# A change to a kernel

A Trainium2 kernel in raw Bass. Each change is traced through the code before it is run; then its result is given, and at the end why.

## The inputs

From the reference program:

~~~python
D_MODEL = 1024
BATCH = 1
SEQ = 256
DEPTH = 1
DEC_BATCH = 8
DEC_SEQ = 8
PAST_LEN = 2048
PAGE_SIZE = 128
W_LRU = D_MODEL
N_LRU_BLOCKS = 8
LRU_BLOCK = W_LRU // N_LRU_BLOCKS
CONV_WIDTH = 4
LRU_C = 8.0
RWKV_HEAD = 64
N_RWKV_HEADS = D_MODEL // RWKV_HEAD
W_RWKV = N_RWKV_HEADS * RWKV_HEAD
LORA_W = 64
LORA_A = 64
LORA_G = 160
RWKV_COLS = 3 * W_RWKV + LORA_W + LORA_A + LORA_G
GN_EPS = 64e-5
IN_COLS = 2 * W_LRU + RWKV_COLS + 2 * D_MODEL
N_GROUPS = 4
EXPERTS_PER_GROUP = 8
N_EXPERTS = N_GROUPS * EXPERTS_PER_GROUP
D_EXPERT = 256
TOP_K_INNER = 2
NORM_EPS = 1e-6
kernel_name = 'hawk_rwkv7_hier_moe_step'
~~~

The reference program's inputs, by name, type and shape:

~~~text
x_prompt: float32 [1, 256, 1024]
x_sample: float32 [8, 8, 1024]
state_conv: float32 [1, 8, 3, 1024]
state_lru: float32 [1, 8, 1024]
state_shift: float32 [1, 8, 3360]
state_wkv: float32 [1, 8, 16, 64, 64]
norm1: float32 [1, 1024]
w_in: float32 [1, 1024, 7456]
conv_w: float32 [1, 4, 1024]
conv_b: float32 [1, 1024]
lru_wx: float32 [1, 8, 128, 128]
lru_bx: float32 [1, 1024]
lru_wa: float32 [1, 8, 128, 128]
lru_ba: float32 [1, 1024]
lru_a_param: float32 [1, 1024]
rwkv_mu: float32 [1, 3360]
rwkv_w0: float32 [1, 1024]
rwkv_w2: float32 [1, 64, 1024]
rwkv_a0: float32 [1, 1024]
rwkv_a2: float32 [1, 64, 1024]
rwkv_g2: float32 [1, 160, 1024]
rwkv_k_k: float32 [1, 1024]
rwkv_k_a: float32 [1, 1024]
rwkv_r_k: float32 [1, 16, 64]
rwkv_ln_w: float32 [1, 1024]
rwkv_ln_b: float32 [1, 1024]
w_out: float32 [1, 1024, 1024]
norm2: float32 [1, 1024]
router_group: float32 [1, 1024, 4]
router_group_b: float32 [1, 4]
router_expert: float32 [1, 1024, 32]
router_expert_b: float32 [1, 32]
exp_gate: float32 [1, 32, 1024, 256]
exp_up: float32 [1, 32, 1024, 256]
exp_down: float32 [1, 32, 256, 1024]
final_norm: float32 [1024]
~~~

## The kernel

This version passes the check below. Parts that the changes do not touch are left out, as marked.

~~~python
from contextlib import ExitStack
import concourse.bass as bass
from concourse import mybir
F32 = mybir.dt.float32
I32 = mybir.dt.int32
U32 = mybir.dt.uint32
ALU = mybir.AluOpType
ACT = mybir.ActivationFunctionType
AX = mybir.AxisListType
P = 128
D = 1024
KC = D // P
NPROMPT = 256
NB, TB = 8, 8
NSAMPLE = NB * TB
N = NPROMPT + NSAMPLE
TILES = [(0, 128), (128, 128), (256, 64)]
HEAD = 64
PAIRS = 8
CH = 64
NCH = NPROMPT // CH
RWKV = 3 * D + 64 + 64 + 160
NMU = 27
GN_EPS = 64e-5
EPS = 1e-6
E_M05 = 0.6065306597126334
NG, NE_G, NE, DE = 4, 8, 32, 256
CAP = 64
NOV = (2 * N) // (CAP + 1)
ROWS = (NE + NOV) * CAP
COL = {"lx": 0, "ly": D, "r": 2 * D, "k": 3 * D, "v": 4 * D, "gl": 2 * D + RWKV, "gr": 3 * D + RWKV}
NEXT = ("zw", "r", "za", "k", "v", "ss", "lx")
TURN = [("ly", "a"), ("bon", "a"), ("zw", "a"), ("za", "a"), ("r", "a"), ("k", "a"), ("v", "a"), ("gl", "a"),
        ("gx", "a"), ("ga", "a"), ("ss", "d"), ("g", "d"), ("gr", "a"), ("mean", "d"), ("lx", "a"), ("var", "a")]
class Products:
    def __init__(self, order, before):
        self.names, self.engines = [n for n, _ in order], [e for _, e in order]
        self.order, self.before = order, [x[1] for x in before]
    def bank(self, name):
        return (len(self.before) + self.names.index(name)) % 2
    def made(self, i, name):
        return i * len(TURN) + (len(self.before) + self.names.index(name) + 1)
    def taken(self, i, j):
        e = self.engines[j]
        return e, i * sum(x == e for _, x in TURN) + (self.before.count(e) + self.engines[:j + 1].count(e))
AHEAD = Products([(n, dict(TURN)[n]) for n in ("r", "zw", "za", "k", "v", "ss", "lx")], [])
FULL = Products(TURN, AHEAD.order)
LAST = Products([x for x in TURN if x[0] not in NEXT], AHEAD.order)
VEC = {"conv_w": 0, "conv_b": 32, "lru_bx": 40, "lru_ba": 48, "a_param": 56, "w0": 64, "a0": 72,
       "k_k": 80, "k_a": 88, "r_k": 96, "ln_w": 104, "ln_b": 112, "norm1": 120}
CONST = {}
# ... lines 52 to 57 left out
NCONST = _at
NFIRST = CONST["blk"][0]
def make_consts():
# ... lines 61 to 64 left out
    def put(name, a):
        c[:a.shape[0], CONST[name][0]:CONST[name][0] + a.shape[1]] = a
    put("ident", (r == q) * 1.0)
    put("blk", (r // HEAD == q // HEAD) * 1.0)
    put("blkmean", (r // HEAD == q // HEAD) / HEAD)
    r6, q6 = r % CH, q[:, :CH]
    put("maskp", np.concatenate([r6 < q6, r6 <= q6], 1) * 1.0)
    same6 = r6 // TB == q6 // TB
    put("masks", np.concatenate([same6 & (r6 < q6), same6 & (r6 <= q6)], 1) * 1.0)
    lev = []
    for k in range(6):
        m = 1 << k
        lev.append((r6 // (2 * m) == q6 // (2 * m)) & (r6 // m % 2 == 1) & (q6 // m % 2 == 0))
    put("lev", np.concatenate(lev, 1) * 1.0)
    t = np.arange(N)
    start = np.where(t < NPROMPT, t % CH == 0, t % TB == 0)
    put("m0", np.tile(1.0 - start, (P, 1)))
    put("m1", np.tile(start * 1.0, (P, 1)))
    put("tri", (r < q) * 1.0)
    put("ones", np.ones((P, P)))
    put("bm", (r6 // TB == np.arange(8)[None]) * 1.0)
    put("i64", (r6 == q6) * 1.0)
    put("e64", np.tile(np.arange(NE) * CAP, (P, 1)))
    put("g4", np.tile(NG - np.arange(NG), (P, 1)))
    put("g8", np.tile(NE_G - np.arange(NE_G), (P, 1)))
    put("j9", np.tile(np.arange(NOV), (P, 1)))
    put("misc", np.tile([[-0.5 * E_M05, GN_EPS, EPS, 1.0]], (P, 1)))
# ... lines 92 to 94 left out
    def __init__(self, eng, sem, i=0, per=0, before=0):
        self.eng, self.sem, self.base, self.n = eng, sem, (i * per + before if per else 0), 0
    def go(self, ins):
        ins.then_inc(self.sem, 1)
        self.n += 1
    def wait(self):
        self.eng.wait_ge(self.sem, self.base + self.n)
    def step(self, ins):
        self.go(ins)
        self.wait()
DVE_AHEAD = 30
DVE_LRU, DVE_TAIL = 4, 5
DVE_PER = 53
def hawk_rwkv7_moe(nc, a, o):
    ctx = ExitStack()
    with ctx:
        def sb(name, shape, dt=F32):
            return ctx.enter_context(nc.sbuf_tensor(name, shape, dt))
        sems = {}
        def S(name):
            if name not in sems:
                sems[name] = ctx.enter_context(nc.semaphore("s_" + name))
            return sems[name]
        bank = [ctx.enter_context(nc.psum_tensor(f"bank{j}", [P, 512], F32)) for j in range(8)]
        consts = sb("consts_sb", [P, NCONST])
        def C(name):
            return consts[:, CONST[name][0]:CONST[name][1]]
        ident, blk = C("ident"), C("blk")
        lev = C("lev").rearrange("p (k t) -> p k t", k=6)
# ... lines 124 to 128 left out
        half = sb("half", [P, 32])
# ... lines 130 to 133 left out
        w2a2 = sb("w2a2", [P, P])
# ... lines 135 to 149 left out
        def part(*shape):
            n = 1
            for x in shape:
                n *= x
            v = wkv[:, at[0]:at[0] + n]
            at[0] += n
            names = "abcd"[:len(shape)]
            return v.rearrange(f"p ({' '.join(names)}) -> p {' '.join(names)}", **dict(zip(names, shape))) if len(shape) > 1 else v
# ... lines 158 to 172 left out
        am = scratch[:, 0:1280].rearrange("p (u e x c) -> p u e x c", u=5, e=2, x=2)
        Y, Yd = part(5, CH), part(4, 2, CH)
        X, W, AK = part(5, CH), part(5, CH), part(5, CH)
        TM = part(960)
        UV = part(10, HEAD)
        Sst = part(NCH, P)
        bk = vecs[:, 13 * N:15 * N].rearrange("p (u x c) -> p u x c", u=5, x=2)
        def chunks(ap):
            return ap.rearrange("p (u c) -> p u c", c=CH)
        def BK(u, e):
            j, h = u // 2, u % 2
            c = 768 + HEAD * e if u == 4 else 384 * j + 128 * e + HEAD * h
            return TM[:, c:c + HEAD]
        def TA(u):
            c = 896 if u == 4 else 384 * (u // 2) + 256 + HEAD * (u % 2)
            return TM[:, c:c + HEAD]
        def UVs(u, e):
            return 8 + e if u == 4 else 4 * (u // 2) + 2 * e + u % 2
        def at64(e):
            return slice(64 * e, 64 * e + 64)
        def place(u, e):
            return (at64(e), slice(256, N)) if u == 4 else (at64(u % 2), slice(CH * (2 * (u // 2) + e), CH * (2 * (u // 2) + e) + CH))
# ... lines 195 to 230 left out
        OH = [sb("OH1", [P, 3, NG, NE_G]), sb("OH2", [P, 3, NG, NE_G])]
# ... lines 232 to 242 left out
        xn2d = nc.dram_tensor("xn2d", (N, D), F32, kind="Internal").ap()
        tab = nc.dram_tensor("tab", (ROWS, 1), F32, kind="Internal").ap()
        ybuf = nc.dram_tensor("ybuf", (ROWS, D), F32, kind="Internal").ap()
# ... lines 246 to 248 left out
        def vcol(name, i, j=0):
            return vT[:, bass.ds(i + (VEC[name] + j), 1)]
        def tpbank(L, name):
            return bank[L.bank(name)][:, 0:N]
        def tp_ready(eng, L, i, name):
            eng.wait_ge(S("tp"), L.made(i, name))
        def taken(eng, L, i, name):
            e, n = L.taken(i, L.names.index(name))
            eng.wait_ge(S("taken_" + e), n)
        def seq(ap, at, pad, a0, a1):
            return ap[:, at:at + NB * (pad + TB)].rearrange("p (b t) -> p b t", b=NB)[:, :, a0:a1]
        def s88(ap):
            return ap.rearrange("p (b t) -> p b t", b=NB)
        w_in = a["w_in"][0].rearrange("(k p) n -> p k n", p=P)
        @block.sync
        def _(sp):
            for t in range(2):
                sp.dma_start(xt[:, t, :], a["x_prompt"][0, t * P:t * P + P, :]).then_inc(S("x_in"), 16)
            sp.dma_start(xt[0:64, 2, :], a["x_sample"].rearrange("b t d -> (b t) d")).then_inc(S("x_in"), 16)
            sp.dma_start(shrows, a["state_shift"][0]).then_inc(S("st_in"), 16)
            sp.dma_start(strows[0:24, :], a["state_conv"].rearrange("o b j d -> (o b j) d")).then_inc(S("st_in"), 16)
            sp.dma_start(strows[24:32, :], a["state_lru"][0]).then_inc(S("st_in"), 16)
            sp.dma_start(wbuf["lx"][:], w_in[:, :, 5 * D:5 * D + 128]).then_inc(S("w_lx"), 16)
            sp.dma_start(wbuf["ly"][:], w_in[:, :, 5 * D + 128:5 * D + 256]).then_inc(S("w_ly"), 16)
            sp.dma_start(wbuf["gl"][:, :, 0:32], w_in[:, :, 5 * D + 256:5 * D + 288]).then_inc(S("w_gl"), 16)
            sp.dma_start(consts[:, NFIRST:], a["consts"][:, NFIRST:]).then_inc(S("const_in"), 16)
            small = ((w2a2[0:64, :], a["rwkv_w2"][0]), (w2a2[64:128, :], a["rwkv_a2"][0]))
            lora = ((g2a[:], a["rwkv_g2"][0, 0:128]), (g2b[:], a["rwkv_g2"][0, 128:160]))
            heads = a["state_wkv"][0].rearrange("(b x) (q h) v k -> h x v b q k", h=2, x=2)
            def next_loads(i, p):
                if i is not None:
                    free(i, "lx")
                for n in ("r", "k", "v", "lx"):
                    src = w_in[:, :, bass.ds(p * P + COL[n], P)]
                    if i is None and n == "lx":
                        sp.wait_ge(S("pre_mm"), 3)
                    sp.dma_start(wbuf[n][:], src).then_inc(S("w_" + n), 16)
                for dst, src in small:
                    sp.dma_start(dst, src[:, bass.ds(p * P, P)]).then_inc(S("w2a2_in"), 16)
            def free(i, n):
                if isinstance(i, int) and i == 0:
                    sp.wait_ge(S("tp"), AHEAD.made(0, n))
                else:
                    sp.wait_ge(S("tp"), FULL.made(i + -1, n))
            def own_loads(i, first):
                for n in ["ly", "gl", "gr"]:
                    src = w_in[:, :, bass.ds(i * P + COL[n], P)]
                    if not first:
                        sp.wait_ge(S("tp"), FULL.made(i + -1, n))
                    sp.dma_start(wbuf[n][:], src).then_inc(S("w_" + n), 16)
                    if n == "ly":
                        if not first:
                            sp.wait_ge(S("s0t"), i)
                        for h in range(2):
                            for x in range(2):
                                src = heads[h, x, :, :, bass.ds(i, 1), :].rearrange("v b q k -> v b (q k)")
                                sp.dma_start(s0raw[at64(x), :, HEAD * h:HEAD * h + HEAD], src).then_inc(S("s0_in"), 16)
                for j, name in enumerate(("lru_wx", "lru_wa")):
                    src = a[name][0].rearrange("n d e -> d n e")[:, bass.ds(i, 1), :].rearrange("d n e -> d (n e)")
                    sp.dma_start(wxa[:, j, :], src).then_inc(S("wxa_in"), 16)
                for dst, src in lora:
                    src = src[:, bass.ds(i * P, P)]
                    sp.dma_start(dst, src).then_inc(S("g2_in"), 16)
            next_loads(None, 0)
            own_loads(0, True)
# ... lines 314 to 325 left out
            sp.dma_start(x1[0:64, 2, :], a["x_sample"].rearrange("b t d -> (b t) d")).then_inc(S("x1_in"), 16)
            sp.dma_start(norm2b, a["norm2"].broadcast_to([P, D])).then_inc(S("x1_in"), 16)
            def gu_src(name, e):
                return a[name][0].rearrange("e (p k) f -> p e (k f)", k=KC)[:, bass.ds(e, 1), :].rearrange("p e x -> p (e x)")
            def dn_src(e):
                return a["exp_down"][0].rearrange("e (j p) d -> p e j d", p=P)[:, bass.ds(e, 1)].rearrange("p e j d -> p (e j) d")
            def weights(j, e, sem, before=None):
                if before is not None:
                    sp.wait_ge(S("gu"), before)
                for g, name in enumerate(("exp_gate", "exp_up")):
                    sp.dma_start(wgu[j][:, g].rearrange("p k f -> p (k f)"), gu_src(name, e)).then_inc(S(sem), 16)
                if before is not None:
                    sp.wait_ge(S("dn"), before)
                sp.dma_start(wdn[j], dn_src(e)).then_inc(S(sem), 16)
# ... lines 340 to 356 left out
            sp.wait_ge(S("fin0"), 1)
            sp.dma_start(fnb, a["final_norm"].rearrange("(a d) -> a d", a=1).broadcast_to([P, D])).then_inc(S("fn_in"), 16)
            for t in range(2):
                sp.wait_ge(S("y_fin"), t + 1)
# ... lines 361 to 388 left out
            def gather(j, e, sem):
                pool.indirect_dma_start(xg[j], None, xn2d, bass.IndirectOffsetOnAxis(ap=e, axis=0)).then_inc(S(sem), 16)
# ... lines 391 to 399 left out
            def carry(cell):
                nc.gpsimd.tensor_tensor(ovf[0:1, cell:cell + 1], misc[0:1, 0:1], misc[0:1, 0:1], ALU.add).then_inc(S("o_idx"), 1)
# ... lines 402 to 418 left out
        def _(pe):
# ... lines 420 to 447 left out
            def room(L, i, name):
                j = L.names.index(name) - 2
                if j < 0 and L is not AHEAD:
                    L, i = (AHEAD, 0) if isinstance(i, int) and i == 0 else (FULL, i + -1)
                    j += len(L.names)
                if j >= 0:
                    e, n = L.taken(i, j)
                    pe.wait_ge(S("taken_" + e), n)
            def proj(L, i, name, p, k0=0, k1=KC, needs=None):
                if k0 == 0:
                    room(L, i, name)
                    pe.wait_ge(S("w_" + name), p * 16 + (32 if name in ("lx", "ly", "gl") else 16))
                for k in range(k0, k1):
                    if needs and k == k1 - 1:
                        needs()
                    q = mm(tpbank(L, name), wbuf[name][:, k, :], xnT[:, k, :], start=(k == 0), stop=(k == KC - 1))
                if k1 == KC:
                    q.then_inc(S("tp"), 1)
            def single(L, i, name, lhsT, rhs):
                room(L, i, name)
                mm(tpbank(L, name), lhsT, rhs, start=True, stop=True).then_inc(S("tp"), 1)
            def zw(L, i, p):
                pe.wait_ge(S("lw"), 1)
                pe.wait_ge(S("w2a2_in"), p * 32 + 32)
                single(L, i, "zw", w2a2[0:64, :], lw[0:64, 0, :])
            def za(L, i):
                single(L, i, "za", w2a2[64:128, :], lw[64:128, 0, :])
            def ss(L, i, p):
                pe.wait_ge(S("kk2"), p + 1)
                single(L, i, "ss", blk, kk2[:])
            def turned(out, top, x, unit):
                return mm(out, x, unit, start=True, stop=True) if top else tr(out, x, unit)
            def turn(i, first, last):
                L = LAST if last else FULL
# ... lines 482 to 485 left out
                def own(u, part):
                    e = 1 if part else 0
                    b = bank[2 + u % 2] if u < 4 else bank[7 if e else 4]
                    rows, cols = place(u, e)
                    c, n = 256 * (u // 2) + 128 * e if u < 4 else 0, cols.start // CH
                    if part == 0:
                        return mm(b[:, c:c + 128], bk[rows, n].rearrange("p x c -> p (x c)"), ar[rows, 0:2, cols], start=True, stop=True)
                    x = part - 1
                    return mm(b[at64(1 - x), c:c + 128], bk[rows, n, x], ar[rows, 0:2, cols], start=True, stop=True)
                for j in range(2):
                    for part in range(3):
                        for u in (2 * j, 2 * j + 1):
                            q = own(u, part)
                            if j == 1 and part == 2:
                                q.then_inc(S("big"), 1)
                for part in range(3):
                    q = own(4, part)
                q.then_inc(S("big"), 1)
                pe.wait_ge(S("rkk"), i + 1)
                single(L, i, "bon", blk, rkk[:])
                for j in range(2):
                    b, c0 = bank[5 + j], 128 * j
                    if not last:
                        if j == 0:
                            zw(L, i, i + 1)
                        else:
                            za(L, i)
                    for e in range(2):
                        cols = slice(c0 + CH * e, c0 + CH * e + CH)
                        turned(b[at64(e), 128 * e:128 * e + 128], e, bk[:, 2 * j + e, 0], ident)
                        turned(b[at64(1 - e), 128 * e:128 * e + 128], 1 - e, bk[:, 2 * j + e, 1], ident)
                        turned(b[at64(1 - e), 384:512], 1 - e, vm[:, cols], ident)
                    tr(b[:, 256:384], ar[:, 0, c0:c0 + 128], ident).then_inc(S("tm_ps"), 1)
                pe.wait_ge(S("am"), i * 3 + 3)
                for h in range(2):
                    unit = ident[:, at64(h)]
                    mm(bank[7][at64(h), 64 * h:64 * h + 64], bk[:, 4, 0], unit, start=True, stop=True)
                    mm(bank[7][at64(1 - h), 64 * h:64 * h + 64], bk[:, 4, 1], unit, start=True, stop=True)
                    mm(bank[7][at64(h), 128:192], ar[:, 0, 256:N], unit, start=True, stop=True)
# ... lines 525 to 528 left out
                    q = tr(bank[4][:, 128 * b:128 * b + 128], s0raw[:, b, :], ident)
                q.then_inc(S("s0t"), 1)
                def ahead(n, half, needs):
                    if n == "gl":
                        proj(L, i, n, i, 4 * half, 4 * half + 4, needs)
                    elif not last:
                        proj(L, i, n, i + 1, 4 * half, 4 * half + 4, needs)
                    else:
                        needs()
                def w_needs(k):
                    pe.wait_ge(S("lvX"), i * 5 + k)
                def x_needs(k):
                    pe.wait_ge(S("lvW"), i * 6 + k + 1)
                    if k < 5:
                        pe.wait_ge(S("lvY"), i * 6 + k)
                def level_w(k):
                    for u in range(5 if k < 3 else 4):
                        for e in range(2):
                            q = mm(bank[2][at64(e), 64 * u:64 * u + 64], am[at64(e), u, e, 0, :], X[at64(e), u, :] if k else C("i64")[at64(e), :],
                                   start=True, stop=True)
                    q.then_inc(S("lvA"), 1)
                def level_x(k):
                    for u in range(5 if k < 3 else 4):
                        for e in range(2):
                            q = mm(bank[3][at64(e), 64 * u:64 * u + 64], Y[at64(e), u, :], W[at64(e), u, :], start=True, stop=True)
                    q.then_inc(S("lvB"), 1)
                def akv_needs():
                    pe.wait_ge(S("tm"), i * 3 + 3)
                    w_needs(1)
                level_w(0)
                ahead("r", 0, akv_needs)
                for u in range(5):
                    for e in range(2):
                        q = mm(bank[5][at64(e), 64 * u:64 * u + 64], am[at64(1 - e), u, e, 0, :], UV[at64(1 - e), UVs(u, e), :],
                               start=True, stop=True)
                q.then_inc(S("akv"), 1)
                for k, n in ((1, "r"), (2, "k"), (3, "v"), (4, "gl")):
                    if k > 1:
                        ahead(n, 0, lambda: w_needs(k))
                    level_w(k)
                    ahead(n, 1, lambda: x_needs(k))
                    level_x(k)
# ... lines 571 to 581 left out
                mm(tpbank(L, "g"), g2a[:], lw[:, 1, :], start=True, stop=False)
                mm(tpbank(L, "g"), g2b[:], lw[0:32, 2, :], start=False, stop=True).then_inc(S("tp"), 1)
                for u in range(4):
                    for e in range(2):
                        q = mm(bank[3][at64(e), 64 * u:64 * u + 64], W[at64(e), u, :], Y[at64(e), u, :], start=True, stop=True)
                q.then_inc(S("lvB"), 1)
                room(L, i, "gr")
                pe.wait_ge(S("w_gr"), i * 16 + 16)
                def gate(k0, needs=None):
                    for k in range(k0, k0 + 2):
                        if needs and k == k0 + 1:
                            needs()
                        q = mm(tpbank(L, "gr"), wbuf["gr"][:, k, :], xnT[:, k, :], start=(k == 0), stop=(k == KC - 1))
                    if k0 == KC - 2:
                        q.then_inc(S("tp"), 1)
                def u_needs():
                    pe.wait_ge(S("akv_c"), i + 1)
                    pe.wait_ge(S("lvY"), i * 6 + 6)
                gate(0, u_needs)
                for u in range(5):
# ... lines 602 to 650 left out
                def lx(k0, k1):
                    for k in range(k0, k1):
                        q = mm(tpbank(L, "lx"), wbuf["lx"][:, k, :], xnT[:, k, :], start=(k == 0), stop=(k == KC - 1))
                    return q
# ... lines 655 to 674 left out
            def sample(b, i):
                for h in range(2):
                    c = slice(64 * h, 64 * h + 64)
                    q = mm(bank[7][c, 16 * b:16 * b + 16], s0T[c, b, :], ar[c, 1:3, 256 + TB * b:256 + TB * b + TB],
                           start=False, stop=True, skip_group_check=True)
                return q
# ... lines 681 to 706 left out
            def x2(t):
                n = TILES[t][1]
                pe.wait_ge(S("xn2"), t + 1)
                for j in range(2):
                    if t:
                        pe.wait_ge(S("xn2T"), 2 * t + j - 1)
                    for c in range(4):
                        d = (4 * j + c) * P
                        q = tr(bank[0 if j else 7][:, c * P:c * P + n], xn2[0:n, t, d:d + P], ident[0:n, 0:n])
                    q.then_inc(S("x2T_ps"), 1)
# ... lines 717 to 755 left out
            def T(b, src):
                for k in range(KC):
                    q = tr(b[:, CAP * k:CAP * k + CAP], src[:, k:D:KC], ident[0:CAP, 0:CAP])
                return q
            def GU(b, xT, w):
                for k in range(KC):
                    for f in range(2):
                        q = mm(b[64 * f:64 * f + 64, 0:256], xT[:, k, :], w[:, :, k, 128 * f:128 * f + 128],
                               start=(k == 0), stop=(k == KC - 1))
                return q
            def DN(b, w):
                for j in range(2):
                    for d in range(2):
                        q = mm(b[64 * d:64 * d + 64, :], hT[:, 64 * j:64 * j + 64], w[:, j, 512 * d:512 * d + 512],
                               start=(j == 0), stop=(j == 1))
                return q
# ... lines 772 to 820 left out
        def _(act):
            A = nc.scalar.activation
            act.dma_start(consts[:, 0:NFIRST], a["consts"][:, 0:NFIRST]).then_inc(S("first_in"), 16)
            for name, key in (("norm1", "norm1"), ("conv_w", "conv_w"), ("conv_b", "conv_b"), ("lru_bx", "lru_bx"),
# ... lines 825 to 832 left out
                else:
                    src = src.rearrange("o (c p) -> (o c) p", p=P)
                act.dma_start(vrows[VEC[name]:VEC[name] + n, :], src).then_inc(S("vec_in"), 16)
            act.wait_ge(S("zeroed"), 1)
            act.dma_start(murows[0:26, :], a["rwkv_mu"][0, 0:26 * P].rearrange("(c p) -> c p", p=P)).then_inc(S("st_in"), 16)
# ... lines 838 to 844 left out
            for t, (_, n) in enumerate(TILES):
                A(rowst[0:n, 3 + t:4 + t], rowst[0:n, t:t + 1], ACT.Sqrt, bias=misc[0:n, 2:3], scale=1.0 / D).then_inc(S("rms"), 1)
            act.wait_ge(S("vecc"), 1)
            A(lst[:, 0, :], vT[:, VEC["a_param"]:VEC["a_param"] + 8], ACT.Abs).then_inc(S("lsa"), 1)
            act.wait_ge(S("lsa"), 1)
            A(lst[:, 1, :], lst[:, 0, :], ACT.Exp, scale=-1.0).then_inc(S("lsa"), 1)
            act.wait_ge(S("lsa"), 2)
            A(lst[:, 2, :], lst[:, 1, :], ACT.Ln, bias=misc[:, 3:4]).then_inc(S("lsa"), 1)
            for j, (n, w) in enumerate((("r", 128), ("k", 128), ("v", 32))):
                act.wait_ge(S("pre_mm"), j + 1)
# ... lines 855 to 859 left out
            A(lw[:, 1, :], lw[:, 1, :], ACT.Tanh, scale=0.5)
            A(lw[0:32, 2, :], lw[0:32, 2, :], ACT.Tanh, scale=0.5).then_inc(S("lwt"), 1)
            def evac_pad(L, i, name, buf, pad):
                tp_ready(act, L, i, name)
                A(buf[:, pad:pad + 256], tpbank(L, name)[:, 0:256], ACT.Copy)
                A(seq(buf, pad + 256, pad, pad, pad + TB), s88(tpbank(L, name)[:, 256:N]), ACT.Copy).then_inc(S("taken_a"), 1)
            def evac_mix(L, i, p, n):
                act.wait_ge(S("mixed"), p * 3 + (1 + "rkv".index(n)))
                evac_pad(L, i, n, pad1[n], 1)
            def decay(L, i, p):
                if L is AHEAD:
                    tp_ready(act, L, i, "zw")
                    act.wait_ge(S("dve_pre"), 11)
                    A(tw[:], tpbank(L, "zw"), ACT.Tanh, bias=half[:, bass.ds(p, 1)], scale=0.5).then_inc(S("taken_a"), 1)
                taken(act, L, i, "zw")
                if L is not AHEAD:
                    act.wait_ge(S("ops"), i + 1)
                A(dec[:], tw[:], ACT.Exp, bias=misc[:, 0:1], scale=-0.5 * E_M05).then_inc(S("dec"), 1)
            def rate(L, i, p):
                tp_ready(act, L, i, "za")
                A(ta[:], tpbank(L, "za"), ACT.Tanh, bias=half[:, bass.ds(p + 8, 1)], scale=0.5).then_inc(S("taken_a"), 1)
            def key(p):
                act.wait_ge(S("mixed"), p * 3 + 5)
                A(kk2[:], km[:], ACT.Square, scale=vT[:, bass.ds(p + VEC["k_k"], 1)]).then_inc(S("kk2"), 1)
            def norm(L, i):
                taken(act, L, i, "ss")
                A(nrm[:], nrm[:], ACT.Sqrt).then_inc(S("nrm"), 1)
            def turn(i, first, last):
                L = LAST if last else FULL
                if not first:
                    act.wait_ge(S("supd"), i)
                tp_ready(act, L, i, "ly")
                A(ysq[:], tpbank(L, "ly"), ACT.Square)
                A(ysb[:], tpbank(L, "ly"), ACT.Copy).then_inc(S("taken_a"), 1)
                tp_ready(act, L, i, "bon")
                A(kk2[:], tpbank(L, "bon"), ACT.Copy).then_inc(S("taken_a"), 1)
                for j in range(2):
                    if not last:
                        if j == 0:
                            tp_ready(act, L, i, "zw")
                            A(tw[:], tpbank(L, "zw"), ACT.Tanh, bias=half[:, bass.ds(i + 1, 1)], scale=0.5).then_inc(S("taken_a"), 1)
                        else:
                            rate(L, i, i + 1)
                    b = bank[5 + j]
                    act.wait_ge(S("tm_ps"), i * 3 + (j + 1))
                    A(TM[:, 384 * j:384 * j + 384], b[:, 0:384], ACT.Copy)
                    for e in range(2):
                        q = A(UV[at64(1 - e), 4 * j + 2 * e:4 * j + 2 * e + 2, :],
                              b[at64(1 - e), 384:512].rearrange("p (h v) -> p h v", h=2), ACT.Copy)
                    q.then_inc(S("tm"), 1)
                act.wait_ge(S("tm_ps"), i * 3 + 3)
                A(TM[:, 768:960], bank[7][:, 0:192], ACT.Copy)
                for h in range(2):
                    q = A(UV[at64(1 - h), 8 + h, :], bank[7][at64(1 - h), 192:256], ACT.Copy)
                q.then_inc(S("tm"), 1)
# ... lines 915 to 920 left out
                act.wait_ge(S("u_gelu"), i + 1)
                A(tu[:], tu[:], ACT.Tanh, scale=0.7978845608028654).then_inc(S("tu"), 1)
                if not last:
                    evac_mix(L, i, i + 1, "r")
# ... lines 925 to 927 left out
                tp_ready(act, L, i, "gl")
                A(tgl[:], tpbank(L, "gl"), ACT.Tanh, scale=0.5).then_inc(S("taken_a"), 1)
                tp_ready(act, L, i, "gx")
                A(tgx[:], tpbank(L, "gx"), ACT.Tanh, bias=half[:, bass.ds(i + 16, 1)], scale=0.5).then_inc(S("taken_a"), 1)
                tp_ready(act, L, i, "ga")
                A(tga[:], tpbank(L, "ga"), ACT.Tanh, bias=half[:, bass.ds(i + 24, 1)], scale=0.5).then_inc(S("taken_a"), 1)
                taken(act, L, i, "ga")
                A(la[:], tga[:], ACT.Exp, bias=ls4[:, bass.ds(i, 1)], scale=ls4[:, bass.ds(i, 1)])
                A(lth[:], tga[:], ACT.Tanh, bias=ls4[:, bass.ds(i, 1)], scale=ls4[:, bass.ds(i, 1)]).then_inc(S("la"), 1)
                def u_copy(c):
                    j, e = c // 2, c % 2
                    act.wait_ge(S("u_ps"), i * NCH + c + 1)
                    A(UV[at64(e), 4 * j + 2 * e:4 * j + 2 * e + 2, :],
                      bank[6][at64(e), 128 * j:128 * j + 128].rearrange("p (h v) -> p h v", h=2), ACT.Copy).then_inc(S("uv"), 1)
# ... lines 942 to 956 left out
                tp_ready(act, L, i, "gr")
                A(tgr[:], tpbank(L, "gr"), ACT.Tanh, scale=0.5).then_inc(S("taken_a"), 1)
                act.wait_ge(S("m2"), i + 1)
                A(lm[:], lm[:], ACT.Sqrt).then_inc(S("lm"), 1)
# ... lines 961 to 972 left out
                tp_ready(act, L, i, "var")
                A(gns[:], tpbank(L, "var"), ACT.Sqrt, bias=misc[:, 1:2]).then_inc(S("taken_a"), 1)
                A(warm[:], misc[:, 3:4], ACT.Tanh)
                act.wait_ge(S("sout"), i + 1)
# ... lines 977 to 994 left out
            def root(t, k, ready):
                n = TILES[t][1]
                act.wait_ge(S(ready), t + 1)
                A(xn2[0:n, t, :], x1[0:n, t, :], ACT.Square, accum_out=rowst[0:n, t:t + 1]).then_inc(S("sumsq"), 1)
                act.wait_ge(S("sumsq"), 3 * k + t + 1)
                A(rowst[0:n, 3 + t:4 + t], rowst[0:n, t:t + 1], ACT.Sqrt, bias=misc[0:n, 2:3], scale=1.0 / D).then_inc(S("rms"), 1)
            def cols(t):
                t0, n = TILES[t]
                for j in range(2):
                    act.wait_ge(S("x2T_ps"), 2 * t + j + 1)
                    A(xn2T[:, 4 * j:4 * j + 4, t0:t0 + n],
                      bank[0 if j else 7][:].rearrange("p (c t) -> p c t", c=4)[:, :, 0:n], ACT.Copy).then_inc(S("xn2T"), 1)
                act.dma_start(xn2d[t0:t0 + n, :], xn2[0:n, t, :]).then_inc(S("xn2d"), 16)
# ... lines 1008 to 1036 left out
            def yout(e, b):
                for d in range(2):
                    act.dma_start(yrows[:, bass.ds(e, 1), 512 * d:512 * d + 512].rearrange("s e d -> s (e d)"),
                                  ye[64 * d:64 * d + 64, b, :]).then_inc(S(f"y_out{b}"), 16)
            def xcols(b):
                A(xgT[:, b], bank[b][:].rearrange("p (k s) -> p k s", k=KC), ACT.Copy).then_inc(S("gT"), 1)
# ... lines 1043 to 1084 left out
        def _(dve):
            TT, TS, STT, CP = nc.vector.tensor_tensor, nc.vector.tensor_scalar, nc.vector.scalar_tensor_tensor, nc.vector.tensor_copy
            MS = nc.vector.memset
            MUL, ADD, SUB, MAX, MIN = ALU.mult, ALU.add, ALU.subtract, ALU.max, ALU.min
# ... lines 1089 to 1143 left out
            def mixed(ch, L, i, p, n, out):
                taken(dve, L, i, n)
                mix(ch, pad1[n], P, p + 8 * "rkv".index(n), out[:], "mixed")
                dve.wait_ge(S("mixed"), p * 3 + (4 + "rkv".index(n)))
            def key(ch, p):
                ch.go(TS(kk[:], km[:], vcol("k_k", p), None, MUL))
            def decays(ch, p):
                dve.wait_ge(S("dec"), p + 1)
                ch.step(TT(wsh[:, 1:N], dec[:, 0:N - 1], C("m0")[:, 1:N], MUL))
                ch.step(nc.vector.tensor_tensor_scan(ex[:], wsh[:], C("m1"), 0.0, MUL, ADD))
                ch.step(TT(rD[:], ex[:], dec[:], MUL))
                ch.step(nc.vector.reciprocal(rD[:], rD[:]))
            def rates(ch, L, i, p):
                taken(dve, L, i, "za")
                ch.step(TS(ta[:], ta[:], 0.5, 0.5, MUL, ADD))
                ch.step(TS(kp[:], ta[:], 1.0, vcol("k_a", p), SUB, MUL))
                ch.step(STT(kp[:], kp[:], 1.0, km[:], ADD, MUL))
                STT(rkk[:], rm[:], vcol("r_k", p), kp[:], MUL, MUL).then_inc(S("rkk"), 1)
            def scaled(ch):
                ch.go(TT(bk[:, :, 1], chunks(kp[:]), chunks(rD[:]), MUL))
                ch.go(TT(ta[:], ta[:], rD[:], MUL))
            def norm2(L, i):
                tp_ready(dve, L, i, "ss")
                TS(nrm[:], tpbank(L, "ss"), 1e-24, None, MAX).then_inc(S("taken_d"), 1)
            def operands(ch, p, part):
                if part == 0:
                    dve.wait_ge(S("nrm"), p + 1)
                    ch.step(nc.vector.reciprocal(nrm[:], nrm[:]))
                    return
                ch.step(TT(kk[:], kk[:], nrm[:], MUL))
                ch.go(STT(ar[:, 0, :], kk[:], -1.0, ex[:], MUL, MUL))
                ch.step(TT(bk[:, :, 0], chunks(kk[:]), chunks(ta[:]), MUL))
            def totals(ch):
                ch.step(TT(Dc[:], ex[:], dec[:], MUL))
                TT(ar[:, 1, :], rm[:], Dc[:], MUL).then_inc(S("ops"), 1)
            def lru_end(L, i, p):
                ch = Chain(dve, S("dve_lru"), p, DVE_LRU)
                step = ch.step
                step(nc.vector.tensor_tensor_scan(hbuf[:], la[:], tgx[:], 0.0, MUL, ADD))
                ch.go(CP(lastL[:, bass.ds(p, 1), 27:36], hbuf[:, None, 255:N:TB]))
                step(STT(lruo[:], tu[:], 0.25, hbuf[:], MUL, MUL))
                taken(dve, L, i, "gl")
                step(STT(lruo[:], tgl[:], 1.0, lruo[:], ADD, MUL))
                assert ch.n == DVE_LRU, ch.n
# ... lines 1188 to 1200 left out
            def turn(i, first, last):
                L = LAST if last else FULL
# ... lines 1203 to 1209 left out
                for h in range(2):
                    dve.wait_ge(S("big"), i * 3 + h + 1)
                    TT(am[:, h:4:2].rearrange("p j e x c -> p j e (x c)"), bank[2 + h][:].rearrange("p (j e c) -> p j e c", j=2, e=2),
                       C("maskp")[:, None, None, :].broadcast_to([P, 2, 2, 128]), MUL).then_inc(S("am"), 1)
                dve.wait_ge(S("big"), i * 3 + 3)
                for e in range(2):
                    q = TT(am[:, 4, e].rearrange("p x c -> p (x c)"), bank[7 if e else 4][:, 0:128], C("masks"), MUL)
                    if e == 0:
                        go(q)
                q.then_inc(S("am"), 1)
                dve.wait_ge(S("am"), i * 3 + 3)
                ch.wait()
                taken(dve, L, i, "ly")
                step(TS(ysq[:], ysq[:], 0.044715, 1.0, MUL, ADD))
                TT(tu[:], ysq[:], ysb[:], MUL).then_inc(S("u_gelu"), 1)
                taken(dve, L, i, "bon")
                go(TT(bon[:], kk2[:], vm[:], MUL))
                def level_w(k):
                    n = 5 if k < 3 else 4
                    dve.wait_ge(S("lvA"), i * 6 + k + 1)
                    TT(W[:, 0:n, :], bank[2][:, 0:64 * n].rearrange("p (u c) -> p u c", c=CH),
                       lev[:, k, None, :].broadcast_to([P, n, CH]), MUL).then_inc(S("lvW"), 1)
                def level_x(k):
                    n = 5 if k < 3 else 4
                    if k:
                        dve.wait_ge(S("lvB"), i * 5 + k)
                        TT(X[:, 0:n, :], X[:, 0:n, :], bank[3][:, 0:64 * n].rearrange("p (u c) -> p u c", c=CH), ADD).then_inc(S("lvX"), 1)
                    else:
                        dve.wait_ge(S("lvW"), i * 6 + 1)
                        TT(X[:], W[:], C("i64")[:, None, :].broadcast_to([P, 5, CH]), ADD).then_inc(S("lvX"), 1)
                    dve.wait_ge(S("lvX"), i * 5 + k + 1)
                    nc.vector.transpose(Y[:, 0:n, :], X[:, 0:n, :]).then_inc(S("lvY"), 1)
                level_w(0)
                level_x(0)
                taken(dve, L0, i0, "lx")
                go(CP(seq(pad3, 259, 3, 0, 3), cvT[:, bass.ds(i, 1), 0:24].rearrange("p o (b j) -> p (o b) j", j=3)))
                go(CP(lastL[:, bass.ds(i, 1), 0:3], pad3[:, None, 256:259]))
                step(CP(lastL[:, bass.ds(i, 1), 3:27].rearrange("p o (b j) -> p (o b) j", j=3), seq(pad3, 259, 3, 8, 11)))
                step(TS(cacc[:, 0:344], pad3[:, 0:344], vcol("conv_w", i), vcol("conv_b", i), MUL, ADD))
                level_w(1)
                for j in (1, 2):
                    step(STT(cacc[:, 0:344], pad3[:, j:344 + j], vcol("conv_w", i, 8 * j), cacc[:, 0:344], MUL, ADD))
                go(STT(xc[:, 0:256], pad3[:, 3:259], vcol("conv_w", i, 24), cacc[:, 0:256], MUL, ADD))
                STT(s88(xc[:, 256:N]), seq(pad3, 259, 3, 3, 11), vcol("conv_w", i, 24), seq(cacc, 259, 3, 0, 8), MUL, ADD)\
                    .then_inc(S("xc"), 1)
                level_x(1)
# ... lines 1256 to 1274 left out
                step(STT(tgx[:], tgx[:], 1.0, xc[:], ADD, MUL))
                dve.wait_ge(S("lvB"), i * 5 + 5)
                if first:
                    dve.wait_ge(S("blank"), 1)
                for e in range(2):
                    q = TT(Yd[at64(e), :, e, :], Y[at64(e), 0:4, :], bank[3][at64(e), 0:256].rearrange("p (u c) -> p u c", c=CH), ADD)
                q.then_inc(S("lvY"), 1)
                if not last:
                    mixed(ch, L, i, i + 1, "v", vm)
                def state(c):
                    dve.wait_ge(S("st_ps"), i * NCH + c + 1)
                    STT(Sst[:, c, :], bank[5][:, 128 * c:128 * c + 128], Dc[:, CH * c + CH - 1:CH * c + CH], blk, MUL, MUL)                        .then_inc(S("state"), 1)
                state(0)
                dve.wait_ge(S("la"), i + 1)
# ... lines 1289 to 1311 left out
                tp_ready(dve, L, i, "g")
                STT(gg[:], tgr[:], 1.0, tpbank(L, "g"), ADD, MUL).then_inc(S("taken_d"), 1)
                if not last:
                    operands(ch, i + 1, 0)
                dve.wait_ge(S("su"), i + 1)
                step(TT(s1T[:], s0T[:], bank[2][:].rearrange("p (b v) -> p b v", b=NB), ADD))
                TT(s1T[:], s1T[:], Dc[:, 256 + TB - 1:N:TB, None].broadcast_to([P, NB, 64]), MUL).then_inc(S("supd"), 1)
                tp_ready(dve, L, i, "mean")
                dve.wait_ge(S("yT"), i + 1)
                TT(yc[:], yT[:], tpbank(L, "mean"), SUB).then_inc(S("taken_d"), 1)
                if not last:
                    operands(ch, i + 1, 1)
# ... lines 1324 to 1354 left out
            EQ, GE, GT, LE = ALU.is_equal, ALU.is_ge, ALU.is_gt, ALU.is_le
            RED = nc.vector.tensor_reduce
            ob = [bank[j] for j in (0, 3, 4, 6, 2)]
            dve.wait_ge(S("x1_in"), 48)
            def scale(t, gains, sem):
                n = TILES[t][1]
                step(nc.vector.reciprocal(rowst[0:n, 6 + t:7 + t], rowst[0:n, 3 + t:4 + t]))
                dst = xn2 if sem == "xn2" else x1
                STT(dst[0:n, t, :], x1[0:n, t, :], rowst[0:n, 6 + t:7 + t], gains[0:n, :], MUL, MUL).then_inc(S(sem), 1)
# ... lines 1364 to 1378 left out
            def col(j):
                return r1[:, :, j:j + 1]
            def first_max(x, m, pref, cnd, out, n):
                step(RED(col(m), x, AX.X, MAX))
                step(TT(cnd, x, col(m).broadcast_to([P, 3, n]), EQ))
                step(TT(cnd, cnd, pref[:, None, :].broadcast_to([P, 3, n]), MUL))
                step(RED(col(m + 10), cnd, AX.X, MAX))
                step(TT(out, cnd, col(m + 10).broadcast_to([P, 3, n]), EQ))
# ... lines 1387 to 1418 left out
            OH_S = le[:].rearrange("p t e g -> p t (e g)")
# ... lines 1420 to 1438 left out
            def outputs(i, j, first):
                dve.wait_ge(S("dn"), i * 4 + (j + 1))
                if not (first and j < 2):
                    dve.wait_ge(S(f"y_out{j % 2}"), i * 64 + 32 * (j // 2))
                CP(ye[:, j % 2, :], bank[6 + j % 2][:]).then_inc(S("ye"), 1)
            def experts(i, first):
                for j in range(4):
                    dve.wait_ge(S("th"), i * 4 + (j + 1))
                    STT(th, th, 1.0, bank[2 + j % 2][:, 0:128], ADD, MUL).then_inc(S("thg"), 1)
                    dve.wait_ge(S("thg"), i * 4 + (j + 1))
                    if not (first and j == 0):
                        dve.wait_ge(S("hT_ps"), i * 4 + j)
                    STT(hh, th, 0.5, bank[2 + j % 2][:, 128:256], MUL, MUL).then_inc(S("h"), 1)
                    if j:
                        outputs(i, j - 1, first)
                    elif not first:
                        outputs(i + -1, 3, False)
# ... lines 1456 to 1471 left out
            def combine(t):
                n = TILES[t][1]
                dve.wait_ge(S(f"ya{t}"), 32)
                step(STT(x1[0:n, t, :], ya[0][0:n, t, :], r1[0:n, t, 8:9], x1[0:n, t, :], MUL, ADD))
                STT(x1[0:n, t, :], ya[1][0:n, t, :], r1[0:n, t, 9:10], x1[0:n, t, :], MUL, ADD).then_inc(S("x2r"), 1)
# ... lines 1477 to 1484 left out
_INS = ['x_prompt', 'x_sample', 'state_conv', 'state_lru', 'state_shift', 'state_wkv', 'norm1', 'w_in', 'conv_w', 'conv_b',
# ... lines 1486 to 1488 left out
_OUTS = [("y_p", (1, 256, 1024)), ("y_s", (8, 8, 1024)), ("conv_p", (1, 1, 3, 1024)), ("lru_p", (1, 1, 1024)),
         ("shift_p", (1, 1, 3360)), ("wkv_p", (1, 1, 16, 64, 64)), ("conv_s", (1, 8, 3, 1024)), ("lru_s", (1, 8, 1024)),
         ("shift_s", (1, 8, 3360)), ("wkv_s", (1, 8, 16, 64, 64))]
def kernel(**inputs):
# ... lines 1493 to 1501 left out
    for name, x in given.items():
        arrays[f"in_{name}"] = x
        ins[name] = nc.dram_tensor(f"in_{name}", x.shape, _mybir.dt.from_np(x.dtype), kind="ExternalInput").ap()
    for name, shape in _OUTS:
        outs[name] = nc.dram_tensor(f"out_{name}", shape, _mybir.dt.float32, kind="ExternalOutput").ap()
# ... lines 1507 to 1510 left out
~~~

## The check

Each version is built for the chip and then run in the instruction-level simulator with its race detector on. The run must end, and the outputs must be finite and agree with the reference within bounds. A version can fail by a data race, a semaphore race, a deadlock, NaN or inf, wrong values, a read of memory that it has not written, or a refusal by the build. The simulator fills memory that was never written with NaN and refuses most reads of bytes that still belong to an earlier tile.

## Change 1, to the kernel above

~~~diff
--- before.py
+++ after.py
@@ -75,6 +75,7 @@
     for k in range(6):
         m = 1 << k
         lev.append((r6 // (2 * m) == q6 // (2 * m)) & (r6 // m % 2 == 1) & (q6 // m % 2 == 0))
+    lev[0] = (r6 // 2 == q6 // 2) & (r6 < q6)
     put("lev", np.concatenate(lev, 1) * 1.0)
     t = np.arange(N)
     start = np.where(t < NPROMPT, t % CH == 0, t % TB == 0)
@@ -104,7 +105,7 @@
         self.wait()
 DVE_AHEAD = 30
 DVE_LRU, DVE_TAIL = 4, 5
-DVE_PER = 53
+DVE_PER = 55
 def hawk_rwkv7_moe(nc, a, o):
     ctx = ExitStack()
     with ctx:
@@ -277,14 +278,16 @@
             heads = a["state_wkv"][0].rearrange("(b x) (q h) v k -> h x v b q k", h=2, x=2)
             def next_loads(i, p):
                 if i is not None:
+                    free(i, "za")
+                for dst, src in small:
+                    sp.dma_start(dst, src[:, bass.ds(p * P, P)]).then_inc(S("w2a2_in"), 16)
+                if i is not None:
                     free(i, "lx")
                 for n in ("r", "k", "v", "lx"):
                     src = w_in[:, :, bass.ds(p * P + COL[n], P)]
                     if i is None and n == "lx":
                         sp.wait_ge(S("pre_mm"), 3)
                     sp.dma_start(wbuf[n][:], src).then_inc(S("w_" + n), 16)
-                for dst, src in small:
-                    sp.dma_start(dst, src[:, bass.ds(p * P, P)]).then_inc(S("w2a2_in"), 16)
             def free(i, n):
                 if isinstance(i, int) and i == 0:
                     sp.wait_ge(S("tp"), AHEAD.made(0, n))
@@ -505,11 +508,9 @@
                 single(L, i, "bon", blk, rkk[:])
                 for j in range(2):
                     b, c0 = bank[5 + j], 128 * j
-                    if not last:
-                        if j == 0:
-                            zw(L, i, i + 1)
-                        else:
-                            za(L, i)
+                    if j and not last:
+                        zw(L, i, i + 1)
+                        za(L, i)
                     for e in range(2):
                         cols = slice(c0 + CH * e, c0 + CH * e + CH)
                         turned(b[at64(e), 128 * e:128 * e + 128], e, bk[:, 2 * j + e, 0], ident)
@@ -538,14 +539,13 @@
                 def w_needs(k):
                     pe.wait_ge(S("lvX"), i * 5 + k)
                 def x_needs(k):
-                    pe.wait_ge(S("lvW"), i * 6 + k + 1)
+                    pe.wait_ge(S("lvW"), i * 5 + k)
                     if k < 5:
                         pe.wait_ge(S("lvY"), i * 6 + k)
                 def level_w(k):
                     for u in range(5 if k < 3 else 4):
                         for e in range(2):
-                            q = mm(bank[2][at64(e), 64 * u:64 * u + 64], am[at64(e), u, e, 0, :], X[at64(e), u, :] if k else C("i64")[at64(e), :],
-                                   start=True, stop=True)
+                            q = mm(bank[2][at64(e), 64 * u:64 * u + 64], am[at64(e), u, e, 0, :], X[at64(e), u, :], start=True, stop=True)
                     q.then_inc(S("lvA"), 1)
                 def level_x(k):
                     for u in range(5 if k < 3 else 4):
@@ -555,7 +555,6 @@
                 def akv_needs():
                     pe.wait_ge(S("tm"), i * 3 + 3)
                     w_needs(1)
-                level_w(0)
                 ahead("r", 0, akv_needs)
                 for u in range(5):
                     for e in range(2):
@@ -894,12 +893,10 @@
                 tp_ready(act, L, i, "bon")
                 A(kk2[:], tpbank(L, "bon"), ACT.Copy).then_inc(S("taken_a"), 1)
                 for j in range(2):
-                    if not last:
-                        if j == 0:
-                            tp_ready(act, L, i, "zw")
-                            A(tw[:], tpbank(L, "zw"), ACT.Tanh, bias=half[:, bass.ds(i + 1, 1)], scale=0.5).then_inc(S("taken_a"), 1)
-                        else:
-                            rate(L, i, i + 1)
+                    if j and not last:
+                        tp_ready(act, L, i, "zw")
+                        A(tw[:], tpbank(L, "zw"), ACT.Tanh, bias=half[:, bass.ds(i + 1, 1)], scale=0.5).then_inc(S("taken_a"), 1)
+                        rate(L, i, i + 1)
                     b = bank[5 + j]
                     act.wait_ge(S("tm_ps"), i * 3 + (j + 1))
                     A(TM[:, 384 * j:384 * j + 384], b[:, 0:384], ACT.Copy)
@@ -1219,6 +1216,14 @@
                 q.then_inc(S("am"), 1)
                 dve.wait_ge(S("am"), i * 3 + 3)
                 ch.wait()
+                for e in range(2):
+                    q = TT(Y[at64(e), :, :], am[at64(e), :, e, 0, :], lev[at64(e), 0, None, :].broadcast_to([64, 5, CH]), MUL)
+                    if e == 0:
+                        go(q)
+                step(q)
+                TT(Y[:], Y[:], C("i64")[:, None, :].broadcast_to([P, 5, CH]), ADD).then_inc(S("lvY"), 1)
+                dve.wait_ge(S("lvY"), i * 6 + 1)
+                nc.vector.transpose(X[:], Y[:]).then_inc(S("lvX"), 1)
                 taken(dve, L, i, "ly")
                 step(TS(ysq[:], ysq[:], 0.044715, 1.0, MUL, ADD))
                 TT(tu[:], ysq[:], ysb[:], MUL).then_inc(S("u_gelu"), 1)
@@ -1226,21 +1231,15 @@
                 go(TT(bon[:], kk2[:], vm[:], MUL))
                 def level_w(k):
                     n = 5 if k < 3 else 4
-                    dve.wait_ge(S("lvA"), i * 6 + k + 1)
+                    dve.wait_ge(S("lvA"), i * 5 + k)
                     TT(W[:, 0:n, :], bank[2][:, 0:64 * n].rearrange("p (u c) -> p u c", c=CH),
                        lev[:, k, None, :].broadcast_to([P, n, CH]), MUL).then_inc(S("lvW"), 1)
                 def level_x(k):
                     n = 5 if k < 3 else 4
-                    if k:
-                        dve.wait_ge(S("lvB"), i * 5 + k)
-                        TT(X[:, 0:n, :], X[:, 0:n, :], bank[3][:, 0:64 * n].rearrange("p (u c) -> p u c", c=CH), ADD).then_inc(S("lvX"), 1)
-                    else:
-                        dve.wait_ge(S("lvW"), i * 6 + 1)
-                        TT(X[:], W[:], C("i64")[:, None, :].broadcast_to([P, 5, CH]), ADD).then_inc(S("lvX"), 1)
+                    dve.wait_ge(S("lvB"), i * 5 + k)
+                    TT(X[:, 0:n, :], X[:, 0:n, :], bank[3][:, 0:64 * n].rearrange("p (u c) -> p u c", c=CH), ADD).then_inc(S("lvX"), 1)
                     dve.wait_ge(S("lvX"), i * 5 + k + 1)
                     nc.vector.transpose(Y[:, 0:n, :], X[:, 0:n, :]).then_inc(S("lvY"), 1)
-                level_w(0)
-                level_x(0)
                 taken(dve, L0, i0, "lx")
                 go(CP(seq(pad3, 259, 3, 0, 3), cvT[:, bass.ds(i, 1), 0:24].rearrange("p o (b j) -> p (o b) j", j=3)))
                 go(CP(lastL[:, bass.ds(i, 1), 0:3], pad3[:, None, 256:259]))
~~~

### Trace

1. Hunks in order.
   - `make_consts`: `lev[0]` becomes the upper mask of each pair, with the shape unchanged.
   - `DVE_PER` goes from 53 to 55.
   - SP `next_loads`: the two `w2a2` loads move ahead of r/k/v/lx, behind `free(i, "za")`.
   - PE: `zw` and `za` both sit at j==1, between the bank 5 and bank 6 transposes.
   - PE `x_needs` waits lvW at `i * 5 + k`; `level_w(0)` goes (bank 2, lvA).
   - ACT: the `tw` evacuation moves to j==1, before `rate`.
   - DVE: Y and X are built directly from `am` (lvY, lvX); `level_w(0)` and `level_x(0)` go; lvA and lvW count 5 per turn.

2. Is level 0 the same value? Before, bank 2 held `am.T @ i64`, which is am transposed. The old mask kept (odd row, even column) of each pair, identity was added, and Y was the transpose. Now Y = am * lev0 + i64, and the new mask keeps same pair with r<q, that is (2m, 2m+1). X = transpose(Y) therefore has am[2m, 2m+1] at (2m+1, 2m), the same matrix. VectorE's transpose works in 32×32 blocks, and pairs and diagonal never leave the diagonal 32-blocks. The values agree. The sample unit's `masks` also keep r<q within 8-blocks.

3. Does anything else use `lev[0]`? The printed users index `lev[:, k]` from `level_w(k)`, and k now begins at 1. `r6 // 2 == q6 // 2` broadcasts to [128, 64] like its neighbours, so the constant keeps its width.

4. New operands. `Y[at64(e), :, :]`, `am[at64(e), :, e, 0, :]` and the broadcast `lev` are each [64, 5, 64]. Both inputs start at partition 0 for e=0 and at 64 for e=1, so the Trainium skill's hazard of two SBUF inputs in different quadrants does not arise. The add and the transpose start at partition 0. Everything is F32 in SBUF. Unit u, half e reads rows at64(e) of `am[u, e, 0]`, the very lhsT that the removed matmul read, and the mask TTs have written them. Legal, and initialised.

5. Order among the new DVE instructions. `dve.wait_ge(S("am"), i * 3 + 3)` precedes the reads of `am`. The e=0 TT goes through `go(q)`; after the loop `step(q)` increments for e=1 and waits on the total, so both halves of Y land before the in-place add. The add increments lvY, `wait_ge(lvY, i*6+1)` follows, then the transpose reads Y. Each RAW has its semaphore.

6. Chain count: `go` adds 1 and `step` adds 1; the lvY and lvX instructions are outside the chain. The removed `level_w(0)` and `level_x(0)` did not use it. 53 + 2 = 55, matching the constant. The check or use of that total in turn is left out, but it goes by the name.

7. lvX and lvY totals. lvX: transpose 1, plus `level_x(1..4)` 4, gives 5 per turn. lvY: add 1, four transposes, Yd 1, gives 6. Turn 0: lvX reaches 1 at the new transpose; level 1 brings lvX to 2, waited as `i*5+k+1 = 2`, then lvY to 2. Turn 3: bases 15 and 18, first values 16 and 19, matching `w_needs(1)` = 16 and `x_needs(1)` = 19. Turn 7: bases 35 and 42, ending at 40 and 48. They match.

8. lvA and lvW. With levels 1..5 each makes 5 per turn. Turn 0: `level_w(1)` brings lvA to 1; DVE waits `0*5+1`; lvW goes to 1; PE waits 1. Turn 7: 35+1 through 35+5. `x_needs` treats k=5 separately, so the level 5 call goes through it; that call lies in left-out lines of turn. No printed line still uses `i * 6` for these two.

9. Does DVE read X at level 1 with no wait on the new transpose? `level_x(1)` has `dve.wait_ge(S("lvB"), i*5+1)`. PE makes that increment after `akv_needs` → `w_needs(1)`, which waits lvX ≥ i*5+1. When last, `ahead` calls `needs()` outright. The transpose is thus complete; the chain through PE closes it.

10. WAR on Y and X. Previous-turn readers include PE's levels and the u products, plus DVE's Yd. The new writes follow `big ≥ i*3+3`, which PE posts in this turn after all earlier matmuls; the Trainium skill states that matmuls complete in order. DVE's Yd is covered by its lvY increment, which `u_needs` waits for before those matmuls. PE next reads Y under lvY and X under lvX. At level 1, DVE overwrites X and Y only after lvB. Ordered. The aliasing of `wkv` before turn 0 is in left-out lines.

11. Bank 2 after removing PE's `level_w(0)`: `level_w(1)` writes it following `am ≥ i*3+3`, so DVE's mask reads are over. `w_needs(1)` runs just before akv. At level 2, `x_needs(1)` has already waited for the W read. No conflict.

12. Moving `zw`: does bank 5 at j==0 lose an ordering? Its room wait was on `ly`, taken by ACT after `supd ≥ i`. Without it, `bon` still has `room`: index 1 − 2 + 16 = 15, `var` of the previous turn. ACT takes `var` only after its product, which follows `yc` from DVE, issued after `supd` and after the `state` reads of bank 5. At turn 0 room falls on AHEAD's lx, index 6. Bank 5 stays ordered.

13. Product order: PE emits ly, bon, zw, za, then r; ACT takes ly, bon, tm 1, zw, za, tm 2. `tp` and `taken_a` keep their indices. Can it lock? At j=0 ACT waits tm_ps, which PE posts without needing zw. PE's za needs `bon` taken, and ACT takes it before that wait. PE does not wait on ACT's zw until `r`, after tm_ps 2 is posted. No cycle.

14. `w2a2`: for i=0, `free` waits AHEAD za, `tp ≥ 3`; for i=3 it waits 2*16 + 7+3+1 = 43, turn 2's za. In-order matmuls mean zw has read too, so the overwrite with p=i+1 is safe. `zw` waits `(i+1)*32+32`; the new DMAs start only after the old count was met, so no two generations share the semaphore in flight. za precedes lx in both orders, so SP gains no later wait. The initial call has no wait and goes first, into an unused buffer; `free` is defined before any call that reaches it.

15. Weighing: no fault follows from the printed lines. The riskiest new access is DVE's early write of Y against the previous turn's PE reads, closed by `dve.wait_ge(S("big"), i * 3 + 3)`. Next is the unwaited X read at level 1, closed through lvB. Residual risk lies in left-out waits or aliases. The forecast is that it passes.

Verdict before the run: it passes the check (chance of passing: 90 in 100).

### Result

The version passed the check. It also gave the right result on a Trainium2 chip.

## Why change 1 passed

A near version failed with a data race:

~~~text
RaceCondition: Single-core race (core 0)
WRITE(w2a2) without proper synchronization with prior op READ(w2a2) which is PE instruction #94, but this WRITE is only synchronized with PE instructions through #85. The current op is SDMA packets on HWDGE queue of SP (qSPDynamicHW) engines 0,1,2,3,4,5,6,7,8,9,10,11,12,13,14,15 (#27 on engine 0).
Prior Instruction I-693 :  PE Matmult wait:S[s_w2a2_in]>=32 out=[dt.float32@bank1_set:[[512, 128], [1, 320]]] in=[dt.float32@wkv_set:[[6848, 64], [1, 320]], dt.float32@w2a2_set:[[128, 64], [1, 128]]] start_tensor_calc=True stop_tensor_calc=True tile_size=(64, 128) tile_position=(0, 0)  update:S[s_tp]++1
[cut]
~~~

From that version to this one:

~~~diff
--- before.py
+++ after.py
@@ -278,4 +278,6 @@
             heads = a["state_wkv"][0].rearrange("(b x) (q h) v k -> h x v b q k", h=2, x=2)
             def next_loads(i, p):
+                if i is not None:
+                    free(i, "za")
                 for dst, src in small:
                     sp.dma_start(dst, src[:, bass.ds(p * P, P)]).then_inc(S("w2a2_in"), 16)
~~~

The easiest place to break is the early reload of `w2a2`. PE reads that buffer twice for each pair, in `single(L, i, "zw", w2a2[0:64, :], ...)` and then in `za`, and SP overwrites it with the next pair's columns. While the loads stood last in `next_loads`, `free(i, "lx")` protected them, since `lx` comes after both products in `AHEAD` and in `TURN`. Moved to the front, they need a wait of their own, and `free(i, "za")` is it. For i=0 it waits `tp` at 3, AHEAD's third product. `zw` is the second, and matmuls complete in program order, as the Trainium skill states, so za's increment covers both reads.

The near version differs only in lacking those two lines. Its message names PE #94, a matmul on 64 partitions of `w2a2` into `bank1` with `s_w2a2_in>=32`. That is pair 0's `zw`: 0*32+32 is 32, and name index 1 gives bank 1. The overwriting SP DMA was ordered with PE only through #85. It is likely the first reload, `next_loads` with i=0.

The rule comes from the message: a DMA overwriting a buffer must be ordered after its last read. The rest of the change, the directly built X and Y and the lvA and lvW counts of five, also holds.

The trace in hindsight. The forecast was right. Step 14 decided it: it found the new wait, recounted as 3 for i=0 and 32 + 7 + 3 + 1 = 43 for i=3, and closed both PE reads with za's increment, which is just what the near version lacked. 

Steps 6, 8, 10, 12 and 14 lean on left-out lines: the use of the chain total, the level 5 calls, the aliases in `wkv`, the `var` product, and the call of `next_loads` with p=i+1. The pass settles those doubts for the simulator, and the right result on the chip is a run of its own.

To carry over. When a DMA reload moves ahead of a wait that used to cover it, find the last reader of the old contents and check that a wait on that reader's completion stands before the load in its new place.
